# A change to a kernel

A Trainium2 kernel in raw Bass. Each change is traced through the code before it is run; then its result is given, and at the end why.

## The inputs

From the reference program:

~~~python
D_MODEL = 1024
BATCH = 1
SEQ = 128
DEPTH = 2
DEC_BATCH = 1
DEC_SEQ = 128
PAST_LEN = 128
GRID_W = 64
ROPE_THETA = 10000.0
BLOCK_Q = 128
WINDOW = 128
HD = 64
H_A = 8
NOPE_A = 64
ROPE_A = 32
V_A = 64
Q_LORA = 256
KV_LORA = 128
H_B = 8
KVH_B = 2
H_C = 16
KVH_C = 4
AB_IN = Q_LORA + KV_LORA + ROPE_A + H_B * HD + 2 * KVH_B * HD
AB_OUT = H_A * V_A + H_B * HD
C_IN = H_C * HD + 2 * KVH_C * HD
C_OUT = H_C * HD
N_EXPERTS = 16
N_GROUPS = 4
EXPERTS_PER_GROUP = N_EXPERTS // N_GROUPS
TOP_K = 2
D_EXPERT = 512
ALPHA = (2 * DEPTH) ** 0.25
BETA = (8 * DEPTH) ** -0.25
N_EVEN = (DEPTH + 1) // 2
N_ODD = DEPTH // 2
NEG_INF = -1e30
EPS = 1e-6
kernel_name = "hybrid_mla_swa_gqa_moe_diffusion_step"
~~~

The reference program's inputs, by name, type and shape:

~~~text
x_prompt: float32 [1, 128, 1024]
x_sample: float32 [1, 128, 1024]
c: float32 [1, 1024]
cache_mla_ckv: float32 [1, 1, 128, 128]
cache_mla_kpe: float32 [1, 1, 128, 32]
cache_swa_k: float32 [1, 1, 128, 2, 64]
cache_swa_v: float32 [1, 1, 128, 2, 64]
cache_gqa_k: float32 [1, 1, 128, 4, 64]
cache_gqa_v: float32 [1, 1, 128, 4, 64]
c_ctx: float32 [1024]
w_mod: float32 [2, 1024, 6144]
b_mod: float32 [2, 6144]
ln_g: float32 [2, 2, 1024]
ln_b: float32 [2, 2, 1024]
w_in_ab: float32 [1, 1024, 1184]
mla_q_norm: float32 [1, 256]
mla_w_uq: float32 [1, 256, 768]
mla_kv_norm: float32 [1, 128]
mla_w_ukv: float32 [1, 128, 1024]
swa_sink: float32 [1, 8]
w_out_ab: float32 [1, 1024, 1024]
w_in_c: float32 [1, 1024, 1536]
gqa_q_norm: float32 [1, 64]
gqa_k_norm: float32 [1, 64]
w_out_c: float32 [1, 1024, 1024]
router_w: float32 [1024, 16]
router_bias: float32 [16]
exp_w_gate: float32 [2, 16, 1024, 512]
exp_w_up: float32 [2, 16, 1024, 512]
exp_w_down: float32 [2, 16, 512, 1024]
~~~

## The kernel

This version passes the check below. Parts that the changes do not touch are left out, as marked.

~~~python
from contextlib import ExitStack
import numpy as np
import concourse.bass as bass
from concourse import mybir
F32 = mybir.dt.float32
I32 = mybir.dt.int32
ALU = mybir.AluOpType
ACT = mybir.ActivationFunctionType
AX = mybir.AxisListType
P = 128
G = 2
D = 1024
KD = D // P
DEPTH = 2
# ... lines 15 to 17 left out
ALPHA = (2 * DEPTH) ** 0.25
HD = 64
Q_LORA, KV_LORA, ROPE_A, NOPE_A = 256, 128, 32, 64
QK_A = NOPE_A + ROPE_A
H_B, KVH_B = 8, 2
H_C, KVH_C = 16, 4
Z_CKV = Q_LORA
Z_KPE = Z_CKV + KV_LORA
Z_QB = Z_KPE + ROPE_A
Z_KB = Z_QB + H_B * HD
Z_VB = Z_KB + KVH_B * HD
AB_IN = Z_VB + KVH_B * HD
Z_KC = H_C * HD
Z_VC = Z_KC + KVH_C * HD
C_IN = Z_VC + KVH_C * HD
N_EXP, N_GRP, PER_GRP, F_EXP = 16, 4, 4, 512
SLOTS = 64
N_PAIR = N_EXP // 2
N_CHUNKS = G * P // SLOTS
HALF = 512
BLK = 4096
# ... lines 39 to 45 stand in the diff
LN_ROW = 32
def shape_constants():
    t = np.zeros((P, C_COLS), np.float32)
# ... lines 49 to 55 left out
            t[l * N_MOD + c, C_BIAS + 32 * l + 2 * c:C_BIAS + 32 * l + 2 * c + 2] = 1.0
    t[:, C_IOTA:C_IOTA + SLOTS] = np.arange(SLOTS)
# ... lines 58 to 63 stand in the diff
        row, col = (i // GRID_W).astype(np.float32), (i % GRID_W).astype(np.float32)
        ang = np.concatenate([row[:, None] * inv, col[:, None] * inv], axis=-1)
        t[:, cc:cc + width // 2] = np.cos(ang)
        t[:, cs:cs + width // 2] = np.sin(ang)
    return t
def plan_blocks():
# ... lines 70 to 81 stand in the diff
        for heads in ([(0, 1, 2, 3)] if g == 0 else [(0, 1), (2, 3)]):
            units.append((len(units), kind, g, kv, heads))
    for pair in range((KVH_B if layer == 0 else KVH_C) // 2):
# ... lines 85 to 109 left out
def unit_chunks(layer, unit):
    _, kind, g, kv, heads = unit
    base = (4 if layer == 0 else 0) if kind == "gqa" else 0
    return [base + 2 * kv + heads[i] // 2 for i in range(0, len(heads), 2)]
class Turns:
    def __init__(self):
        self.count = [0] * 8
        self.at = {}
    def use(self, key, bank, n=1):
        assert key not in self.at
        self.at[key] = (bank, self.count[bank])
        self.count[bank] += n
def plan_turns():
# ... lines 123 to 126 left out
    for l in range(DEPTH):
        for s in range(2):
# ... lines 129 to 131 left out
            if s == 0:
# ... lines 133 to 153 left out
                for step in attention_steps(l):
# ... lines 155 to 165 left out
                    elif name == "va":
                        t.use(step, 6)
            else:
                t.use(("logits", l), 0)
# ... lines 170 to 194 stand in the diff
                    t.use(("modT", 0, 1), 5)
            for i, key in enumerate([(0, 0), (1, 0), (0, 1), (1, 1)]):
# ... lines 197 to 200 left out
class Chain:
    def __init__(self, eng, sem):
        self.eng, self.sem, self.n, self.off = eng, sem, 0, 0
    def then(self, ins):
        self.n += 1
        ins.then_inc(self.sem, 1)
        self.eng.wait_ge(self.sem, self.off + self.n)
def hybrid_backbone(nc, i_, o_):
    turn = plan_turns()
    order = plan_blocks()
# ... lines 211 to 217 stand in the diff
        def sem(name):
            return ctx.enter_context(nc.semaphore(name))
# ... lines 220 to 223 left out
        const = sb("const", C_COLS)
# ... lines 225 to 252 left out
        wsel = sb("wsel", 32)
        wden = sb("wden", 2)
# ... lines 255 to 260 stand in the diff
        ab = sb("ab", 64)[:].rearrange("p (s a g k) -> p s a g k", s=2, a=2, g=G)
        sc1 = sb("sc1", 2 * KD)[:].rearrange("p (g k) -> p g k", g=G)
        arena = sb("arena", 10176)
        bank = [ctx.enter_context(nc.psum_tensor(f"bank{b}", [P, HALF], F32)) for b in range(8)]
        filled = [sem(f"filled{b}") for b in range(8)]
        drained = [sem(f"drained{b}") for b in range(8)]
        blk_ready = [sem(f"blk_ready{s}") for s in range(RING)]
        blk_free = sem("blk_free")
# ... lines 269 to 281 left out
        s_dve_e = sem("dve_expert_order")
# ... lines 283 to 293 left out
        s_lnT = sem("ln_columns_ready")
        s_affe = sem("affinity_exp")
# ... lines 296 to 301 stand in the diff
            "piece0", "piece1", "used", "oh", "xe", "xeT", "e", "hid", "tp", "hp", "ye", "y", "pool", "dve")}
            for l in range(DEPTH)]
        def cst(c, n, rows_=P):
            return const[0:rows_, c:c + n]
        ident = cst(C_ID, P)
        tri = cst(C_TRI, P)
        ones = cst(C_ONE, P)
        def ar(off, n):
            return arena[:, off:off + n]
        hT = ar(0, G * D).rearrange("p (g k t) -> p g k t", g=G, k=KD)
        xn = ar(2048, G * D).rearrange("p (g d) -> p g d", g=G)
        hr = ar(2048, G * D).rearrange("p (g d) -> p g d", g=G)
        gcopy = ar(0, G * D).rearrange("p (g d) -> p g d", g=G)
# ... lines 315 to 330 left out
        kcT = ar(o1, 768).rearrange("p (j t) -> p j t", j=2)
        cache_kc, cache_vc = ar(o1 + 768, 256), ar(o1 + 1024, 256)
# ... lines 333 to 338 stand in the diff
        ye_sb = ar(7168, D)
        e_sb, s_sb, hid, t_sb = (ar(8192 + 256 * i, 256) for i in range(4))
        hp = ar(9216, 768)
# ... lines 342 to 345 left out
        def block_ap(n):
# ... lines 347 to 353 stand in the diff
            return filled[b], (t + 1 if e is None else e + (t + 1))
        def saved(key, e=None):
            b, t = turn[key]
            return drained[b], (t + 1 if e is None else e + (t + 1))
        def room(eng, key, e=None):
            b, t = turn[key]
            if e is not None:
                eng.wait_ge(drained[b], e + t)
            elif t > 0:
# ... lines 363 to 372 stand in the diff
            return drained[turn[key][0]], 1
        def pb(key):
            return bank[turn[key][0]]
# ... lines 376 to 390 left out
        def kTa(group, b):
            return ar(HALF * b, HALF) if group % 2 == 0 else z[0][:, b, Z_QB:Z_KB]
# ... lines 393 to 398 stand in the diff
        def _(sp):
            def load_block(n):
                kind, l, b = order[n]
                dst = block_ap(n)
                if n >= RING:
                    sp.wait_ge(blk_free, n - RING + 1)
# ... lines 405 to 407 left out
                elif kind == "win":
                    c0, c1 = WIN[l][b]
# ... lines 410 to 417 left out
            def load_pair(l, j, i=None):
                n = exp_n[l] + 6 * j
                e = l * N_EXP + 2 * j if i is None else i * 6 + (l * N_EXP + 2 * j)
                for t, (src, a) in enumerate(((w_gate, 0), (w_up, 0), (w_gate, 1), (w_up, 1), (w_down, 0), (w_down, 1))):
                    m = n + t - RING + 1
                    sp.wait_ge(blk_free, m if i is None else i * 18 + m)
                    dst = block_ap(n + t)
                    if src is w_down:
                        dst = dst.rearrange("p (k c) -> p k c", k=4)
# ... lines 427 to 459 left out
            for n in range(exp_n[0]):
# ... lines 461 to 464 left out
                if n == 6:
                    for dst, name in ((qn_b, "mla_q_norm"), (kvn_b, "mla_kv_norm"), (sink_b, "swa_sink"),
                                      (cqn_b, "gqa_q_norm"), (ckn_b, "gqa_k_norm")):
                        sp.dma_start(dst[:], i_[name][0].partition_broadcast(P)).then_inc(s_load, 16)
# ... lines 469 to 472 left out
                    sp.dma_start(cache_kb, i_["cache_swa_k"][0, 0].rearrange("t h c -> t (h c)")).then_inc(s_cache, 16)
# ... lines 474 to 480 stand in the diff
            for g, name in enumerate(("y_prompt", "y_sample")):
                for hf in range(2):
                    if g == 0:
                        sp.wait_ge(s_xnew, 4 * DEPTH - 1 + hf)
                    else:
                        sp.wait_ge(*saved(("ln", DEPTH - 1, 1, 1, hf)))
                    cols = slice(hf * HALF, (hf + 1) * HALF)
                    sp.dma_start(o_[name][0][:, cols], x[:, g, cols]).then_inc(s_out, 16)
            sp.wait_ge(s_out, 16 * 10)
        @block.tensor
        def _(pe):
# ... lines 492 to 724 left out
            def gates(l, s):
                pe.wait_ge(*saved(("mod", l, 1 + s)))
                for g in range(G):
                    for hf in range(2):
                        mod_row(("gate", l, s, g, hf), l, 3 * s + 2, g, hf)
            def ln_rows(l, s, free=0):
# ... lines 731 to 735 left out
                if (l, s) == (0, 0):
                    pe.wait_ge(*saved(("mod", 0, 2)))
                    mod_columns(0, 1)
                ln_row(("ln", l, s, 1, 1), l, s, 1, 1)
            def route(l):
                key = ("logits", l)
                room(pe, key)
                for g in range(G):
                    pe.wait_ge(*saved(("hT", l, 1, g, 0)))
                    pe.wait_ge(*saved(("hT", l, 1, g, 1)))
                    for k in range(KD):
                        mm = nc.tensor.matmul(pb(key)[:, g * N_EXP:(g + 1) * N_EXP], hT[:, g, k, :], rw[:, k, :],
# ... lines 748 to 758 stand in the diff
                out = pb(key)
                nc.tensor.matmul(out[:, 0:32], tri, chosen[:], start=True, stop=False, skip_group_check=True)
                nc.tensor.matmul(out[:, 16:32], ones, chosen[:, 0:16], start=False, stop=True, skip_group_check=True)
                nc.tensor.matmul(out[:, 64:80], ones, chosen[:, 0:16], start=False, stop=False, skip_group_check=True)
                nc.tensor.matmul(out[:, 64:80], ones, chosen[:, 16:32], start=False, stop=True,
                                 skip_group_check=True).then_inc(*fill(key))
                if l == 0:
                    modulation(1, 0)
            def gather(out, onehot, chunks, width):
                for i, k in enumerate(chunks):
                    for g in range(G):
                        mm = nc.tensor.matmul(out[:, i * width:(i + 1) * width], hr[:, g, k * P:(k + 1) * P],
                                              onehot[:, g, 0:width],
                                              start=(g == 0), stop=(g == 1))
                return mm
            def turn_hidden(out):
# ... lines 775 to 801 stand in the diff
                n = exp_n[l] + 6 * j
# ... lines 803 to 846 stand in the diff
                            mm = nc.tensor.matmul(pb(key)[SLOTS * a:SLOTS * (a + 1), :], hp[:, c:c + SLOTS],
                                                  block_ap(n + 4 + a)[:, kf * D + hf * HALF:
                                                                          kf * D + (hf + 1) * HALF],
                                                  start=(kf == 0), stop=(kf == 3))
                    mm.then_inc(*fill(key))
# ... lines 852 to 859 stand in the diff
                pair(l, 0)
                with pe.Fori(0, 2) as i:
# ... lines 862 to 873 stand in the diff
                most = pe.value_load(over[0:1, 0:1], min_val=0, max_val=G * P)
                with pe.If(most > SLOTS):
                    for g in range(G):
                        for hf in range(2):
                            pe.wait_ge(*saved(("gate", l, 1, g, hf)))
                            pe.wait_ge(*full(("y", l, 1, g, hf)))
                    pe.sem_inc(o["used"], 2)
# ... lines 881 to 947 left out
        def _(dve):
# ... lines 949 to 1058 left out
                ch.then(V.tensor_reduce(mx[b][:, 0:nh], pb(("S", l, u))[:].rearrange("p (h k) -> p h k", h=nh),
                                        AX.X, ALU.max))
# ... lines 1061 to 1068 left out
            def unit_normalise(l, unit):
                u, kind, g, kv, heads = unit
# ... lines 1071 to 1078 left out
            def attention(l):
                units = attention_units(l)
                for step in attention_steps(l):
# ... lines 1082 to 1091 left out
                    elif name == "qa":
                        dve.wait_ge(*full(step))
                        V.tensor_copy(qa.rearrange("p h c -> p (h c)"), pb(step)[:, 0:4 * QK_A]).then_inc(*drain(step))
                        if u >= 2:
                            dve.wait_ge(*saved(step))
                            v = qa[:, :, NOPE_A:QK_A].rearrange("p h (a c) -> p h a c", a=2)
                            rotate(v, cst(C_COSA, 16), cst(C_SINA, 16), qa_cos, qa_sin).then_inc(s_qa, 1)
                    elif name == "va":
                        n = 256 * (1 + u // 2)
                        dve.wait_ge(*full(step))
                        V.tensor_copy(va[u % 2][:, 0:n], pb(step)[:, 0:n]).then_inc(*drain(step))
            def layer_norm(l, s):
                def add_up(g, hf):
                    cols = slice(hf * HALF, (hf + 1) * HALF)
                    key, upd = ("y", l, s, g, hf), xn[:, g, cols]
                    dve.wait_ge(*full(key))
# ... lines 1108 to 1114 stand in the diff
                        ch.then(last)
                        ch.then(V.bn_aggr(bnmv[:, g, :], bnst[:, g].rearrange("p h s -> p (h s)")))
                        V.tensor_scalar(ss[:, g:g + 1], bnmv[:, g, 1:2], EPS, None, ALU.add).then_inc(s_stat, 1)
                def normal(g):
                    dve.wait_ge(s_rstd, root(("ln", l, s, g)))
                    V.tensor_scalar(xn[:, g, :], x[:, g, :], bnmv[:, g, 0:1], rstd[:, g:g + 1], ALU.subtract,
                                    ALU.mult).then_inc(s_xn, 1)
# ... lines 1122 to 1134 left out
                for g in range(G):
                    for hf in range(2):
                        cols = slice(hf * HALF, (hf + 1) * HALF)
# ... lines 1138 to 1160 left out
            def route(l):
# ... lines 1162 to 1197 left out
                w2 = wsel[:].rearrange("p (g e) -> p g e", g=G)
# ... lines 1199 to 1202 left out
                dve.wait_ge(*full(("pos", l)))
                out = pb(("pos", l))
                ch.then(V.tensor_tensor(pg[:, 0:2, :], w2, out[:, 0:32].rearrange("p (g e) -> p g e", g=G), ALU.add))
# ... lines 1206 to 1228 stand in the diff
                most = dve.value_load(over[0:1, 0:1], min_val=0, max_val=G * P)
                with dve.If(most > SLOTS):
                    with dve.Fori(0, n_over) as s:
# ... lines 1232 to 1234 left out
                        V.tensor_copy(ye_ov, bank[7][:]).then_inc(o["ye"], 1)
# ... lines 1236 to 1259 left out
        def _(act):
            A = nc.scalar
            def copy_out(key, dst, src=None):
                act.wait_ge(*full(key))
                A.activation(dst, pb(key)[:] if src is None else src, ACT.Copy).then_inc(*drain(key))
            def modulated(l, s):
                t = 2 * l + s
                act.wait_ge(s_ab, t + 1)
                for g in range(G):
                    for q in range(2 - g):
                        key = ("hT", l, s, g, q)
                        act.wait_ge(*full(key))
                        for k in range(4 * q, 4 * q + 4):
                            ins = A.activation(hT[:, g, k, :], pb(key)[:, (k - 4 * q) * P:(k - 4 * q + 1) * P],
                                               ACT.Identity, bias=ab[:, t % 2, 1, g, k:k + 1],
                                               scale=ab[:, t % 2, 0, g, k:k + 1])
                        ins.then_inc(*drain(key))
            def projected(l):
                for b, (c0, c1) in enumerate(WIN[l]):
                    for g in range(G):
                        key = ("z", l, b, g)
                        dst, src = z[l][:, g, c0:c1], pb(key)[:, 0:c1 - c0]
                        if (l, b) in ((0, 1), (1, 0), (1, 1)):
                            dst = dst.rearrange("p (j v c) -> p j v c", j=4, v=2)
                            src = src.rearrange("p (v j c) -> p j v c", j=4, v=2)
                        copy_out(key, dst, src)
            def unit_exp(l, unit):
                u, kind, g, kv, heads = unit
                b, nh = u % 2, len(heads)
                nk = HALF // nh
                scale = (QK_A if kind == "mla" else HD) ** -0.5
# ... lines 1291 to 1314 left out
            def gates(l, s):
                for g in range(G):
                    for hf in range(2):
                        copy_out(("gate", l, s, g, hf), gcopy[:, g, hf * HALF:(hf + 1) * HALF])
            def route(l):
                key = ("logits", l)
                act.wait_ge(*full(key))
                A.activation(aff[:], pb(key)[:, 0:32], ACT.Exp, scale=-1.0).then_inc(*drain(key))
                for g in range(G):
                    rows_ = hr[:, g, :].rearrange("p (k m) -> p m k", k=KD)
# ... lines 1325 to 1349 stand in the diff
                        pair(l, j, i)
                pair(l, N_PAIR - 1)
            def overflow(l):
# ... lines 1353 to 1355 left out
                with act.If(most > SLOTS):
                    with act.Fori(0, n_over) as s:
                        act.wait_ge(o["xe"], s + 1)
                        A.activation(xeT[0][:, 0:HALF], bank[5][:], ACT.Copy).then_inc(o["xeT"], 1)
# ... lines 1360 to 1365 left out
            for l in range(DEPTH):
# ... lines 1367 to 1376 left out
                if l == 0:
# ... lines 1378 to 1388 left out
                    act.dma_start(o_["new_mla_kpe"][0, 0], zp[:, Z_KPE:Z_QB]).then_inc(s_out, 16)
                    copy_out(("krT",), krT[NOPE_A:QK_A, :], pb(("krT",))[NOPE_A:QK_A, 0:384])
                else:
# ... lines 1392 to 1395 left out
                    for g in range(G):
                        for b in range(3):
                            act.wait_ge(*saved(("z", 1, b, g)))
# ... lines 1399 to 1406 stand in the diff
                    act.dma_start(o_["new_gqa_k"][0, 0].rearrange("t h c -> t (h c)"),
# ... lines 1408 to 1414 left out
                route(l)
# ... lines 1416 to 1422 stand in the diff
        @block.gpsimd
        def _(pool):
            Q = nc.gpsimd
            def inverse_root(key, c0, c1):
                n = root(key)
                pool.wait_ge(s_stat, n)
                Q.tensor_tensor(rstd[:, c0:c1], ss[:, c0:c1], mhalf[:, c0:c1], ALU.pow).then_inc(s_rstd, 1)
            def rope_keys():
                pool.wait_ge(*saved(("krT",)))
                for group in range(4):
                    g = group // 2
                    nk = P * (1 + g)
                    for b in range(1 + g):
                        pool.wait_ge(*full(("kn", group, b)))
# ... lines 1437 to 1439 left out
            def onehots(dst, a, copies, step):
# ... lines 1441 to 1447 stand in the diff
                                               cur[:, 2 + g, a:a + 1], ALU.is_equal, ALU.mult)
                return last
            def slots(l, p, j):
                Q.tensor_copy(cur, pg[:, :, bass.ds(p * 2, 2)] if not isinstance(p, int) else
                              pg[:, :, 2 * p:2 * p + 2]).then_inc(s_pool, 1)
                pool.wait_ge(s_pool, p + (N_PAIR * l + 1))
# ... lines 1454 to 1461 stand in the diff
                pool.wait_ge(*saved(("pos", l)))
                with pool.Fori(0, 2) as i:
                    for j in range(3):
# ... lines 1465 to 1470 stand in the diff
                most = pool.value_load(over[0:1, 0:1], min_val=0, max_val=G * P)
                with pool.If(most > SLOTS):
                    pool.wait_ge(*full(("tp", l), N_EXP - 1))
                    with pool.Fori(0, N_EXP) as e:
                        for c in range(N_CHUNKS - 1):
                            s = e * (N_CHUNKS - 1) + c
                            Q.tensor_copy(cur[:, :, 0], pg[:, :, e]).then_inc(o["pool"], 1)
                            pool.wait_ge(o["pool"], s * 2 + 1)
                            pool.sem_inc(s_tick, 1)
# ... lines 1480 to 1526 left out
~~~

## The check

Each version is built for the chip and then run in the instruction-level simulator with its race detector on. The run must end, and the outputs must be finite and agree with the reference within bounds. A version can fail by a data race, a semaphore race, a deadlock, NaN or inf, wrong values, a read of memory that it has not written, or a refusal by the build. The simulator fills memory that was never written with NaN and refuses most reads of bytes that still belong to an earlier tile. The race detector takes semaphore waits and drains, with what follows from them, as order. Queue order serves between TensorE's matmuls and transposes, except in the row-tile case below; on another engine it does not order a compute instruction's write after an earlier compute instruction's read, whatever the distance. It also counts as data races, when nothing orders them, two engines on one PSUM bank and 32-partition quadrant, reads included; two matmuls from different row tiles of one tiling mode into one bank and quadrant; and two Pool instructions in which different Q7 cores both read or both write the same 16 partitions, the cores being counted from each operand's start partition. A wait on an engine's compute instruction covers its earlier compute instructions. Most reads of SBUF or PSUM bytes last written under another tensor's name are refused, padding included.

## Change 1, to the kernel above

~~~diff
--- before.py
+++ after.py
@@ -39,7 +39,8 @@
 RING = 9
 C_ID, C_TRI, C_ONE, C_SEL, C_BIAS, C_IOTA, C_PRIO, C_LOW, C_COSA, C_SINA, C_COSB, C_SINB = (
     0, 128, 256, 384, 416, 480, 544, 548, 564, 580, 596, 628)
-C_COLS = 660
+C_FIRST = 660
+C_COLS = 676
 SMALL_LOADS = 7 * 16
 N_MOD = 6 * D // HALF
 MOD_PIECES = (range(0, 4), range(4, 8), range(8, 12))
@@ -58,6 +59,7 @@
     t[:, C_PRIO:C_PRIO + N_GRP] = N_GRP - np.arange(N_GRP)
     low = (np.arange(PER_GRP)[None, :] < np.arange(PER_GRP)[:, None])
     t[:, C_LOW:C_LOW + PER_GRP * PER_GRP] = low.reshape(1, -1)
+    t[:, C_FIRST:C_FIRST + N_EXP] = SLOTS * np.arange(N_EXP) + 1
     for width, cc, cs in ((ROPE_A, C_COSA, C_SINA), (HD, C_COSB, C_SINB)):
         n_freq = width // 4
         inv = (1.0 / (ROPE_THETA ** (np.arange(n_freq, dtype=np.float32) / n_freq))).astype(np.float32)
@@ -70,12 +72,18 @@
     order = [("mod", 0, c) for c in MOD_PIECES[0]] + [("win", 0, b) for b in range(3)]
     order += [("mod", 0, c) for c in MOD_PIECES[1]] + [("wout", 0, 1), ("lora", 0, 0), ("wout", 0, 0)]
     order += [("mod", 0, c) for c in MOD_PIECES[2]] + [("mod", 1, c) for c in MOD_PIECES[0]]
-    order += [("exp", 0, b) for b in range(3 * N_EXP)]
-    order += [("mod", 1, c) for c in MOD_PIECES[1]] + [("win", 1, b) for b in range(5)]
+    order += [("exp", 0, b) for b in range(3 * N_EXP)] + [("back", 0, 0)]
+    order += [("mod", 1, c) for c in MOD_PIECES[1]] + [("win", 1, b) for b in range(len(WIN[1]))]
     order += [("mod", 1, c) for c in MOD_PIECES[2]] + [("wout", 1, b) for b in range(2)]
-    order += [("exp", 1, b) for b in range(3 * N_EXP)]
+    order += [("exp", 1, b) for b in range(3 * N_EXP)] + [("back", 1, 0)]
     return order
-WIN = {0: [(0, Z_QB), (Z_QB, Z_KB), (Z_KB, AB_IN)], 1: [(0, 512), (512, 1024), (1024, 1280), (1280, 1408), (1408, C_IN)]}
+def plan_landed(order):
+    total, landed = [0] * RING, []
+    for n, (kind, _, _) in enumerate(order):
+        total[n % RING] += {"lora": 32, "back": 0}.get(kind, 16)
+        landed.append(total[n % RING])
+    return landed
+WIN = {0: [(0, Z_QB), (Z_QB, Z_KB), (Z_KB, AB_IN)], 1: [(0, 512), (512, 1024), (1024, 1280), (1280, C_IN)]}
 def attention_units(layer):
     units = []
     def add(kind, g, kv):
@@ -170,25 +178,22 @@
                 for g in range(G):
                     for q in range(2):
                         t.use(("hr", l, g, q), (1, 2, 3, 1)[2 * g + q])
-                for g in range(G):
-                    for hf in range(2):
-                        t.use(("y", l, 1, g, hf), 2 * g + hf)
                 t.use(("pos", l), 7)
                 if l == 0:
                     t.use(("mod", 1, 0), 4)
                     t.use(("modT", 1, 0), 6)
-                t.use(("gu", l), 4, N_EXP)
-                for pair in range(N_PAIR):
-                    for h in range(2):
-                        t.use(("xe", l, pair, h), 5)
-                    if pair > 0:
-                        t.use(("ye1", l, pair - 1), 5)
-                t.use(("ye1", l, N_PAIR - 1), 5)
+                for a in range(2):
+                    t.use(("gu", l, a), 4 * (1 - a), N_PAIR)
+                    t.use(("xe", l, a), 5 - 4 * a, N_PAIR)
+                    t.use(("ye", l, a), 7 - 5 * a, N_PAIR)
                 t.use(("tp", l), 6, N_EXP)
-                t.use(("ye0", l), 7, N_PAIR)
-            for g in range(G):
-                for hf in range(2):
-                    t.use(("gate", l, s, g, hf), 4 + 2 * hf)
+                t.use(("ohT", l), 3)
+            for i, (g, hf) in enumerate(((0, 0), (0, 1), (1, 0), (1, 1))):
+                t.use(("gate", l, s, g, hf), 4 + 2 * hf if s == 0 else (3, 5, 1, 3)[i])
+            if s == 1:
+                for g in range(G):
+                    for hf in range(2):
+                        t.use(("y", l, 1, g, hf), g + 2 * hf)
             if l == 0:
                 t.use(("mod", s, 2 - s), 5)
                 if s == 0:
@@ -211,7 +216,11 @@
     index = {}
     for n, b in enumerate(order):
         index.setdefault(b, n)
+    landed = plan_landed(order)
     lora_n = index[("lora", 0, 0)]
+    expert_rows = [nc.dram_tensor(f"expert_rows{l}", (N_EXP * SLOTS, D), F32, kind="Internal").ap()
+                   for l in range(DEPTH)]
+    row_pairs = [r.rearrange("(q p) c -> q p c", p=P) for r in expert_rows]
     with ExitStack() as ctx:
         def sb(name, cols, dt=F32):
             return ctx.enter_context(nc.sbuf_tensor(name, [P, cols], dt))
@@ -255,6 +264,9 @@
         pg = sb("pg", 64)[:].rearrange("p (r e) -> p r e", e=N_EXP)
         cur = sb("cur", 8)[:].rearrange("p (r a) -> p r a", a=2)
         cmax = sb("cmax", 1)
+        spot = sb("spot", 4)
+        spot_i = sb("spot_i", 4, I32)
+        share = sb("share", 4)
         over = sb("over", 1, I32)
         lnT_flat = sb("lnT", 64)[:]
         lnT = lnT_flat.rearrange("p (q w t h) -> p t w h q", q=4, w=2, t=2 * DEPTH)
@@ -296,6 +308,10 @@
         s_ch = sem("experts_chosen")
         s_over = sem("overflow_flag")
         s_oh = sem("onehot_ready")
+        s_stored = sem("expert_rows_stored")
+        s_spot = sem("row_numbers_ready")
+        s_back = sem("expert_rows_back")
+        s_taken = sem("expert_rows_taken")
         s_ge = sem("gate_exp_ready")
         s_out = sem("outputs_written")
         ov = [{n: sem(f"ov{l}_{n}") for n in (
@@ -333,6 +349,8 @@
         oT_odd = [ar(o1 + 1280 + 256 * b, 256) for b in range(2)]
         sq = ar(0, 2560).rearrange("p (g h c) -> p g h c", g=G, c=HD)
         rk_gt, rk_eq = ar(9216, 128), ar(9344, 128)
+        sp_in, sp_at, sp_eq = (ar(9472 + 32 * i, 32).rearrange("p (g e) -> p g e", g=G)[:, :, 0:N_EXP - 2]
+                               for i in range(3))
         ov_w = [ar(5504 + 1024 * b, 1024) for b in range(2)]
         oh = [ar(HALF * b, HALF).rearrange("p (g c) -> p g c", g=G) for b in range(3)]
         xeT = [ar(4096 + D * b, D) for b in range(3)]
@@ -347,7 +365,7 @@
             s = n % RING
             return ring[:, s * BLK:(s + 1) * BLK]
         def got(n, i=None):
-            v = 16 * (n // RING + 1) + (16 if n % RING == lora_n % RING and n >= lora_n else 0)
+            v = landed[n]
             return blk_ready[n % RING], (v if i is None else i * 16 + v)
         def full(key, e=None):
             b, t = turn[key]
@@ -363,10 +381,6 @@
                 eng.wait_ge(drained[b], t)
         def root(key):
             return ROOTS.index(key) + 1
-        def in_loop5(value, key, i):
-            return value(key, None if i is None else i * 9)
-        def room5(eng, key, i):
-            room(eng, key, None if i is None else i * 9)
         def fill(key):
             return filled[turn[key][0]], 1
         def drain(key):
@@ -393,6 +407,8 @@
         qTa = [v.rearrange("p (h t) -> p h t", h=4) for v in (ar(1024, HALF), block_ap(lora_n)[:, 2560:3072])]
         va = [ar(1536, HALF), block_ap(lora_n)[:, 3072:3584]]
         exp_n = [index[("exp", l, 0)] for l in range(DEPTH)]
+        back_n = [index[("back", l, 0)] for l in range(DEPTH)]
+        back = [block_ap(n).rearrange("p (g r d) -> p g r d", g=G, r=2) for n in back_n]
         n_over = (N_CHUNKS - 1) * N_EXP
         block = ctx.enter_context(nc.Block())
         @block.sync
@@ -474,7 +490,7 @@
                     sp.dma_start(cache_vb, i_["cache_swa_v"][0, 0].rearrange("t h c -> t (h c)")).then_inc(s_cache, 16)
             load_experts(0)
             overflow(0)
-            for n in range(exp_n[0] + 3 * N_EXP, exp_n[1]):
+            for n in range(back_n[0] + 1, exp_n[1]):
                 load_block(n)
             load_experts(1)
             overflow(1)
@@ -748,11 +764,6 @@
                                               start=(g == 0 and k == 0), stop=(k == KD - 1), skip_group_check=True)
                 mm.then_inc(*fill(key))
                 turn_back(l)
-                for g in range(G):
-                    for hf in range(2):
-                        room(pe, ("y", l, 1, g, hf))
-                        nc.tensor.matmul(pb(("y", l, 1, g, hf))[:], tri[:, 0:1].to_broadcast([P, P]),
-                                         const[:, 0:HALF], start=True, stop=False, skip_group_check=True)
                 key = ("pos", l)
                 room(pe, key)
                 pe.wait_ge(s_ch, l + 1)
@@ -775,27 +786,33 @@
                 for c in range(2):
                     mm = nc.tensor.transpose(out[:, c * P:(c + 1) * P], hid[:, c * P:(c + 1) * P], ident)
                     yield mm
-            def turn_onehots(out, gated):
-                for g in range(G):
-                    mm = nc.tensor.transpose(out[:, 256 + g * P:256 + (g + 1) * P], gated[:, g, P:2 * P], ident)
-                return mm
-            def gate_up(l, a, n, i, e, b):
-                room(pe, ("gu", l), e)
+            def turn_onehots(l, gated):
+                room(pe, ("ohT", l))
+                for g in range(G):
+                    mm = nc.tensor.transpose(pb(("ohT", l))[:, g * P:(g + 1) * P], gated[:, g, P:2 * P], ident)
+                mm.then_inc(*fill(("ohT", l)))
+            def gate_up(l, a, n, i, p, b, free):
+                key = ("gu", l, a)
+                room(pe, key, p)
                 pe.wait_ge(*got(n, i))
                 pe.wait_ge(*got(n + 1, i))
                 s0 = n % RING
                 w = ring[:, s0 * BLK:(s0 + 2) * BLK].rearrange("p (w k f) -> p w k f", w=2, k=KD)
                 for k in range(KD):
                     for hf in range(2):
-                        mm = nc.tensor.matmul(pb(("gu", l))[SLOTS * hf:SLOTS * (hf + 1), :],
+                        mm = nc.tensor.matmul(pb(key)[SLOTS * hf:SLOTS * (hf + 1), :],
                                               xeT[b][:, k * P + SLOTS * a:k * P + SLOTS * (a + 1)],
                                               w[:, :, k, hf * 256:(hf + 1) * 256], start=(k == 0), stop=(k == KD - 1))
-                mm.then_inc(*fill(("gu", l)))
-            def spread_pair(l, hf, last=False):
-                for g in range(G):
-                    yield nc.tensor.matmul(pb(("y", l, 1, g, hf))[:], hp[:, HALF + g * P:HALF + (g + 1) * P],
-                                           ye_sb[:, hf * HALF:(hf + 1) * HALF], start=False, stop=last,
-                                           skip_group_check=True)
+                        if free and (k, hf) == (0, 0):
+                            mm.then_inc(blk_free, 2)
+                mm.then_inc(*fill(key))
+            def hidden_turned(l, a, p):
+                room(pe, ("tp", l), p * 2 + a)
+                pe.wait_ge(*saved(("gu", l, a), p))
+                for q, mm in enumerate(turn_hidden(pb(("tp", l)))):
+                    if (a, q) == (0, 0):
+                        mm.then_inc(blk_free, 2)
+                mm.then_inc(*fill(("tp", l)))
             def pair(l, j, i=None):
                 last = i is None and j == N_PAIR - 1
                 p = j if i is None else i * 3 + j
@@ -803,44 +820,31 @@
                 ri = None if i is None else i * 2
                 first = i is None and j == 0
                 b = j % 3
-                pe.wait_ge(*in_loop5(saved, ("xe", l, j, 0), i))
-                pe.wait_ge(*in_loop5(saved, ("xe", l, j, 1), i))
                 for a in range(2):
-                    e = p * 2 + a
-                    gate_up(l, a, n + 2 * a, ri, e, b)
-                    if not first:
-                        if a == 0:
-                            pe.wait_ge(*saved(("ye0", l), p - 1))
-                        else:
-                            pe.wait_ge(*in_loop5(saved, ("ye1", l, j - 1), i))
-                        for q, mm in enumerate(spread_pair(l, a)):
-                            if (a, q) == (0, 0):
-                                mm.then_inc(blk_free, 2)
-                    if not last:
-                        if a == 0:
-                            pe.wait_ge(s_oh, p + (N_PAIR * l + 2))
-                        room5(pe, ("xe", l, j + 1, a), i)
-                        gather(pb(("xe", l, 0, 0)), oh[(j + 1) % 3], range(4 * a, 4 * a + 4), P
-                               ).then_inc(*fill(("xe", l, 0, 0)))
-                    room(pe, ("tp", l), e)
-                    pe.wait_ge(*saved(("gu", l), e))
-                    for q, mm in enumerate(turn_hidden(pb(("tp", l)))):
-                        if q == 0:
-                            mm.then_inc(blk_free, 2)
-                        if (a, q) == (0, 1):
-                            mm.then_inc(*fill(("tp", l)))
-                turn_onehots(pb(("tp", l)), oh[b]).then_inc(*fill(("tp", l)))
+                    pe.wait_ge(*saved(("xe", l, a), p))
+                for a in range(2):
+                    gate_up(l, a, n + 2 * a, ri, p, b, free=a == 1 or not first)
+                hidden_turned(l, 0, p)
+                if last:
+                    turn_onehots(l, oh[b])
+                    gates(l, 1)
+                    hidden_turned(l, 1, p)
+                else:
+                    pe.wait_ge(s_oh, p + (N_PAIR * l + 2))
+                    ahead = oh[(j + 1) % 3]
+                    room(pe, ("xe", l, 0), p + 1)
+                    gather(pb(("xe", l, 0)), ahead, range(0, 4), P).then_inc(*fill(("xe", l, 0)))
+                    room(pe, ("xe", l, 1), p + 1)
+                    gather(pb(("xe", l, 1)), ahead, range(4, 6), P)
+                    hidden_turned(l, 1, p)
+                    gather(pb(("xe", l, 1))[:, 2 * P:4 * P], ahead, range(6, 8), P).then_inc(*fill(("xe", l, 1)))
                 pe.wait_ge(*saved(("tp", l), p * 2))
                 pe.wait_ge(*saved(("tp", l), p * 2 + 1))
                 pe.wait_ge(*got(n + 4, ri))
                 pe.wait_ge(*got(n + 5, ri))
                 for hf in range(2):
-                    if hf == 0:
-                        room(pe, ("ye0", l), p)
-                        key = ("ye0", l)
-                    else:
-                        room5(pe, ("ye1", l, j), i)
-                        key = ("ye1", l, 0)
+                    key = ("ye", l, hf)
+                    room(pe, key, p)
                     for kf in range(4):
                         for a in range(2):
                             c = 256 * a + (kf % 2) * P + (kf // 2) * SLOTS
@@ -852,8 +856,8 @@
             def experts(l):
                 pe.wait_ge(s_oh, N_PAIR * l + 1)
                 for h in range(2):
-                    room(pe, ("xe", l, 0, h))
-                    gather(pb(("xe", l, 0, h)), oh[0], range(4 * h, 4 * h + 4), P).then_inc(*fill(("xe", l, 0, h)))
+                    room(pe, ("xe", l, h), 0)
+                    gather(pb(("xe", l, h)), oh[0], range(4 * h, 4 * h + 4), P).then_inc(*fill(("xe", l, h)))
                 if l == 0:
                     pe.wait_ge(*saved(("mod", 1, 0)))
                     mod_columns(1, 0)
@@ -862,12 +866,17 @@
                     for j in range(1, 4):
                         pair(l, j, i)
                 pair(l, N_PAIR - 1)
-                gates(l, 1)
+                pe.wait_ge(*saved(("ohT", l)))
                 for hf in range(2):
-                    pe.wait_ge(*(saved(("ye0", l), N_PAIR - 1) if hf == 0 else saved(("ye1", l, N_PAIR - 1))))
-                    for g, mm in enumerate(spread_pair(l, hf, True)):
-                        mm.then_inc(*fill(("y", l, 1, g, hf)))
-                pe.sem_inc(blk_free, 2)
+                    pe.wait_ge(*saved(("ye", l, hf), N_PAIR - 1))
+                    for g in range(G):
+                        key = ("y", l, 1, g, hf)
+                        room(pe, key)
+                        nc.tensor.matmul(pb(key)[:], hp[:, HALF + g * P:HALF + (g + 1) * P],
+                                         ye_sb[:, hf * HALF:(hf + 1) * HALF], start=True, stop=True,
+                                         skip_group_check=True).then_inc(*fill(key))
+                pe.wait_ge(s_taken, l + 1)
+                pe.sem_inc(blk_free, 3)
             def overflow(l):
                 o = ov[l]
                 pe.wait_ge(s_over, l + 1)
@@ -1108,7 +1117,8 @@
                     dve.wait_ge(*saved(("gate", l, s, g, hf)))
                     V.tensor_tensor(upd, pb(key)[:], gcopy[:, g, cols], ALU.mult).then_inc(*drain(key))
                     dve.wait_ge(*saved(key))
-                    ch.then(V.scalar_tensor_tensor(out=x[:, g, cols], in0=x[:, g, cols], scalar=ALPHA, in1=upd,
+                    ch.then(V.scalar_tensor_tensor(out=x[:, g, cols], in0=x[:, g, cols],
+                                                   scalar=ALPHA if s == 0 else 1.0, in1=upd,
                                                    op0=ALU.mult, op1=ALU.add))
                     last = V.bn_stats(bnst[:, g, hf, :], x[:, g, cols])
                     if hf == 1:
@@ -1206,23 +1216,74 @@
                 V.tensor_reduce(cmax[:], out[:, 64:80], AX.X, ALU.max).then_inc(*drain(("pos", l)))
                 dve.wait_ge(*saved(("pos", l)))
                 V.tensor_copy(over[:], cmax[:]).then_inc(s_over, 1)
-            def hidden(gu, order_sem, base, done):
+            def row_numbers(l):
+                first = cst(C_FIRST, N_EXP - 2).unsqueeze(1).to_broadcast([P, G, N_EXP - 2])
+                at, w = pg[:, 0:2, 0:N_EXP - 2], pg[:, 2:4, 0:N_EXP - 2]
+                k2 = spot[:].rearrange("p (g r) -> p g r", g=G)
+                w2 = share[:].rearrange("p (g r) -> p g r", g=G)
+                V.tensor_tensor(sp_at, at, first, ALU.add)
+                ch.then(V.tensor_scalar(sp_in, at, float(SLOTS), None, ALU.is_lt))
+                ch.then(V.tensor_tensor(sp_at, sp_at, sp_in, ALU.mult))
+                V.tensor_tensor(sp_in, sp_in, w, ALU.mult)
+                V.tensor_reduce(k2[:, :, 0], sp_at, AX.X, ALU.max)
+                ch.then(V.tensor_reduce(k2[:, :, 1], sp_at, AX.X, ALU.add))
+                ch.then(V.tensor_tensor(k2[:, :, 1], k2[:, :, 1], k2[:, :, 0], ALU.subtract))
+                for r in range(2):
+                    ch.then(V.tensor_tensor(sp_eq, sp_at, k2[:, :, r:r + 1].to_broadcast([P, G, N_EXP - 2]),
+                                            ALU.is_equal))
+                    ch.then(V.tensor_tensor(sp_eq, sp_eq, sp_in, ALU.mult))
+                    ch.then(V.tensor_reduce(w2[:, :, r], sp_eq, AX.X, ALU.add))
+                ch.then(V.tensor_scalar(spot[:], spot[:], -1.0, 0.0, ALU.add, ALU.max))
+                V.tensor_copy(spot_i[:], spot[:]).then_inc(s_spot, 1)
+            def rows_taken(l):
+                dve.wait_ge(s_back, 64 * (l + 1))
+                for g in range(G):
+                    r0, r1 = back[l][:, g, 0], back[l][:, g, 1]
+                    ch.then(V.tensor_scalar(r0, r0, share[:, 2 * g:2 * g + 1], None, ALU.mult))
+                    ch.then(V.scalar_tensor_tensor(out=r0, in0=r1, scalar=share[:, 2 * g + 1:2 * g + 2], in1=r0,
+                                                   op0=ALU.mult, op1=ALU.add))
+                for g in range(G):
+                    r0 = back[l][:, g, 0]
+                    for hf in range(2):
+                        dve.wait_ge(*saved(("gate", l, 1, g, hf)))
+                    ch.then(V.tensor_tensor(r0, r0, gcopy[:, g], ALU.mult))
+                    last = V.scalar_tensor_tensor(out=x[:, g], in0=x[:, g], scalar=ALPHA, in1=r0,
+                                                  op0=ALU.mult, op1=ALU.add)
+                    if g == 0:
+                        ch.then(last)
+                    else:
+                        last.then_inc(s_taken, 1)
+                        dve.wait_ge(s_taken, l + 1)
+            def hidden(gu, order_sem, base, done, turned=None):
                 V.tensor_scalar(s_sb, e_sb, 1.0, None, ALU.add).then_inc(order_sem, 1)
                 dve.wait_ge(order_sem, base + 1)
                 V.reciprocal(s_sb, s_sb).then_inc(order_sem, 1)
                 dve.wait_ge(order_sem, base + 2)
                 V.tensor_tensor(t_sb, gu[:, 0:256], s_sb, ALU.mult).then_inc(order_sem, 1)
                 dve.wait_ge(order_sem, base + 3)
+                if turned is not None:
+                    dve.wait_ge(*turned)
                 V.tensor_tensor(hid, t_sb, gu[:, 256:512], ALU.mult).then_inc(*done)
+            def both_hidden(l, p):
+                for a in range(2):
+                    dve.wait_ge(s_ge, p * 2 + (N_EXP * l + a + 1))
+                    hidden(pb(("gu", l, a)), s_dve_e, p * 6 + 3 * (N_EXP * l + a), drain(("gu", l, a)),
+                           full(("tp", l), p * 2) if a else None)
+            def first_half_out(l, p):
+                dve.wait_ge(*full(("ye", l, 0), p))
+                V.tensor_copy(ye_sb[:, 0:HALF], pb(("ye", l, 0))[:]).then_inc(*drain(("ye", l, 0)))
             def experts(l):
                 if l == 0:
                     mod_ab(1, 0)
-                with dve.Fori(0, N_PAIR) as p:
-                    for a in range(2):
-                        dve.wait_ge(s_ge, p * 2 + (N_EXP * l + a + 1))
-                        hidden(pb(("gu", l)), s_dve_e, p * 6 + 3 * (N_EXP * l + a), drain(("gu", l)))
-                    dve.wait_ge(*full(("ye0", l), p))
-                    V.tensor_copy(ye_sb[:, 0:HALF], pb(("ye0", l))[:]).then_inc(*drain(("ye0", l)))
+                row_numbers(l)
+                both_hidden(l, 0)
+                first_half_out(l, 0)
+                with dve.Fori(0, N_PAIR - 2) as i:
+                    both_hidden(l, i + 1)
+                    dve.wait_ge(s_stored, i * 16 + 16 * ((N_PAIR - 1) * l + 1))
+                    first_half_out(l, i + 1)
+                both_hidden(l, N_PAIR - 1)
+                rows_taken(l)
             def overflow(l):
                 o = ov[l]
                 dve.wait_ge(s_over, l + 1)
@@ -1325,25 +1386,47 @@
                     for q in range(2):
                         copy_out(("hr", l, g, q), rows_[:, 64 * q:64 * q + 64, :],
                                  pb(("hr", l, g, q))[:].rearrange("p (m k) -> p m k", k=KD))
-            def gate_exp(l, e):
-                act.wait_ge(*full(("gu", l), e))
-                A.activation(e_sb, pb(("gu", l))[:, 0:256], ACT.Exp, scale=-1.0).then_inc(s_ge, 1)
+            def gate_exp(l, a, p):
+                act.wait_ge(*full(("gu", l, a), p))
+                if a == 1:
+                    act.wait_ge(*saved(("gu", l, 0), p))
+                A.activation(e_sb, pb(("gu", l, a))[:, 0:256], ACT.Exp, scale=-1.0).then_inc(s_ge, 1)
+            def hidden_out(l, a, p):
+                act.wait_ge(*full(("tp", l), p * 2 + a))
+                A.activation(hp[:, 256 * a:256 * a + 256], pb(("tp", l))[:, 0:256], ACT.Copy).then_inc(*drain(("tp", l)))
+            def gathered(l, h, p, b):
+                act.wait_ge(*full(("xe", l, h), p))
+                A.activation(xeT[b][:, h * HALF:(h + 1) * HALF], pb(("xe", l, h))[:], ACT.Copy).then_inc(*drain(("xe", l, h)))
+            def half_out(l, hf, p):
+                act.wait_ge(*full(("ye", l, hf), p))
+                A.activation(ye_sb[:, hf * HALF:(hf + 1) * HALF], pb(("ye", l, hf))[:], ACT.Copy
+                             ).then_inc(*drain(("ye", l, hf)))
             def pair(l, j, i=None):
                 p = j if i is None else i * 3 + j
-                for a in range(2):
-                    gate_exp(l, p * 2 + a)
-                    if not (i is None and j == N_PAIR - 1):
-                        act.wait_ge(*in_loop5(full, ("xe", l, j + 1, a), i))
-                        A.activation(xeT[(j + 1) % 3][:, a * HALF:(a + 1) * HALF], pb(("xe", l, 0, 0))[:],
-                                     ACT.Copy).then_inc(*drain(("xe", l, 0, 0)))
-                    act.wait_ge(*full(("tp", l), p * 2 + a))
-                    n = 256 * (1 + a)
-                    A.activation(hp[:, 256 * a:256 * a + n], pb(("tp", l))[:, 0:n], ACT.Copy).then_inc(*drain(("tp", l)))
-                act.wait_ge(*in_loop5(full, ("ye1", l, j), i))
-                A.activation(ye_sb[:, HALF:D], pb(("ye1", l, 0))[:], ACT.Copy).then_inc(*drain(("ye1", l, 0)))
+                last = i is None and j == N_PAIR - 1
+                gate_exp(l, 0, p)
+                gate_exp(l, 1, p)
+                hidden_out(l, 0, p)
+                if last:
+                    copy_out(("ohT", l), hp[:, HALF:HALF + 256], pb(("ohT", l))[:, 0:256])
+                    gates(l, 1)
+                    hidden_out(l, 1, p)
+                    act.wait_ge(s_stored, 16 * (N_PAIR - 1) * (l + 1))
+                    for hf in range(2):
+                        half_out(l, hf, p)
+                else:
+                    gathered(l, 0, p + 1, (j + 1) % 3)
+                    hidden_out(l, 1, p)
+                    gathered(l, 1, p + 1, (j + 1) % 3)
+                    if not (i is None and j == 0):
+                        act.wait_ge(s_stored, p * 16 + 16 * (N_PAIR - 1) * l)
+                    half_out(l, 1, p)
+                    for hf in range(2):
+                        act.wait_ge(*saved(("ye", l, hf), p))
+                    act.dma_start(row_pairs[l][p], ye_sb).then_inc(s_stored, 16)
             def experts(l):
                 for h in range(2):
-                    copy_out(("xe", l, 0, h), xeT[0][:, h * HALF:(h + 1) * HALF])
+                    gathered(l, h, 0, 0)
                 pair(l, 0)
                 with act.Fori(0, 2) as i:
                     for j in range(1, 4):
@@ -1399,8 +1482,7 @@
                         A.activation(sq[:, g].rearrange("p h c -> p (h c)"), z[1][:, g, 0:Z_VC],
                                      ACT.Square).then_inc(s_sq, 1)
                     zp = z[1][:, 0, :]
-                    for b in (3, 4):
-                        act.wait_ge(*saved(("z", 1, b, 0)))
+                    act.wait_ge(*saved(("z", 1, 3, 0)))
                     act.dma_start(o_["new_gqa_v"][0, 0].rearrange("t h c -> t (h c)"),
                                   zp[:, Z_VC:C_IN]).then_inc(s_out, 16)
                     act.wait_ge(s_zfin, 3)
@@ -1416,7 +1498,6 @@
                 if l == 0:
                     copy_out(("mod", 1, 0), mods[1][:])
                 experts(l)
-                gates(l, 1)
                 overflow(l)
                 if l == 0:
                     modulated(1, 0)
@@ -1441,7 +1522,7 @@
                 iota = cst(C_IOTA, SLOTS)
                 c0 = SLOTS * a
                 for g in range(G):
-                    Q.tensor_scalar(dst[:, g, c0:c0 + SLOTS], iota, cur[:, g, a:a + 1], None, ALU.is_equal)
+                    last = Q.tensor_scalar(dst[:, g, c0:c0 + SLOTS], iota, cur[:, g, a:a + 1], None, ALU.is_equal)
                     for d in range(copies):
                         c = c0 + step + SLOTS * d
                         last = Q.tensor_scalar(dst[:, g, c:c + SLOTS], iota, cur[:, g, a:a + 1],
@@ -1454,8 +1535,9 @@
                 b, t = turn[("tp", l)]
                 pool.wait_ge(filled[b], p * 2 + (t - 4))
                 pool.sem_inc(s_tick, 1)
-                onehots(oh[j % 3], 0, 1, P)
-                onehots(oh[j % 3], 1, 1, P).then_inc(s_oh, 1)
+                gated = 1 if j == N_PAIR - 1 else 0
+                onehots(oh[j % 3], 0, gated, P)
+                onehots(oh[j % 3], 1, gated, P).then_inc(s_oh, 1)
                 pool.wait_ge(s_oh, p + (N_PAIR * l + 1))
                 pool.sem_inc(s_tick, 1)
             def experts(l):
@@ -1465,6 +1547,15 @@
                         slots(l, i * 3 + j, j)
                 for p in (6, 7):
                     slots(l, p, p)
+                pool.wait_ge(s_stored, 16 * (N_PAIR - 1) * (l + 1))
+                pool.wait_ge(blk_free, back_n[l] - RING + 1)
+                pool.wait_ge(s_spot, l + 1)
+                for g in range(G):
+                    for r in range(2):
+                        c = 2 * g + r
+                        Q.indirect_dma_start(back[l][:, g, r], None, expert_rows[l],
+                                             bass.IndirectOffsetOnAxis(ap=spot_i[:, c:c + 1], axis=0)
+                                             ).then_inc(s_back, 16)
             def overflow(l):
                 o = ov[l]
                 pool.wait_ge(s_over, l + 1)
~~~

### Trace

1. Hunks in order.
   - Constants: `C_FIRST` at 660, `C_COLS` 676, filled with 64e+1.
   - `plan_blocks`: a "back" block after each layer's experts, `WIN[1]` cut from five blocks to four, `plan_landed` added.
   - `plan_turns`: gu in banks 4/0, xe in 5/1, ye in 7/2, tp in 6, ohT in 3, gates of s=1 in 3,5,1,3, y in g+2hf.
   - New DRAM `expert_rows`, small tiles `spot`, `spot_i`, `share`, four semaphores, and arena views `sp_in/sp_at/sp_eq`.
   - `got` reads `landed`. SP skips the back block.
   - PE: zero-opening of y removed; `gate_up`, `hidden_turned`, `pair` and the tail rewritten.
   - DVE: `row_numbers`, `rows_taken`, new `hidden` waits, ALPHA replaced by 1.0 for s=1.
   - ACT: pair order, row store DMA, gates moved into the last pair.
   - Pool: gated one-hots only for pair 7, four indirect gathers.

2. Ring arithmetic. 4+3+4+3+4+4 = 22, so `exp_n[0]`=22 and `back_n[0]`=70. Then 71+4+4+4+2 = 85, the same start as the old 70+4+5+4+2. Pair starts mod 9 are 4, 1, 7, and their n+2 are 6, 3, 0. None is 8, so the two-block view in `gate_up` never runs off the ring. `back_n[1]`=133.

3. Do load counts survive a block with no load? Block 70 is slot 7. The next block there, 79, gets landed[61]+16, since "back" adds 0. The slot of lora (12, slot 3) gets 32 once. In the loops 18 blocks add 32, and `got(n, i*2)` adds 32 per trip. Consistent.

4. Does `blk_free` still add up? Pair 0 gives 2 (`a == 1`) + 2 (`(a, q) == (0, 0)`) = 4. Pairs 1 to 7 give 6 each. The tail gives 3: two down blocks and the back block. Total 4+42+3 = 49 = 48+1. Each increment sits on a matmul after the last reader of the freed blocks, and matmuls complete in program order. The tail `sem_inc` is a sequencer instruction, but it stands behind waits on `saved(("ye", l, hf), N_PAIR - 1)` and `s_taken`.

5. Can the gathers hit live weights? Pool waits for `back_n[l] - RING + 1` = 62, meaning blocks 0..61 are free. Block 61 is slot 7, the fourth of pair 6. It is counted at 58+4 = 62, from `hidden_turned(l, 0, 6)`. Block 79, the next in slot 7, needs 71, which only the tail supplies after `s_taken`.

6. PSUM turns. Bank 3: hr, ohT, gate(0,0), gate(1,1), y(1,1). Bank 1: hr twice, xe1 ×8, gate(1,0), y(1,0). Bank 5: xe0 ×8, gate(0,1). Bank 0: logits, gu1 ×8, y(0,0). Bank 2: hr, ye1 ×8, y(0,1). PE issues in that order. ACT in the last pair runs ohT copy, gates, `hidden_out(1)`, matching PE's `turn_onehots`, `gates`, `hidden_turned(1)`. The room line of `mod_row` is left out, yet its key takes a turn as before.

7. A loop trip, p=1. PE waits for both xe, fills banks 4 and 0, and transposes a=0 after `saved(("gu", l, 0), p)`. ACT does exp 0, then exp 1 after `saved(("gu", l, 0), p)`, so `e_sb` is not overwritten early. DVE writes `hid` for a=1 only after `full(("tp", l), p * 2)`. For a=0 of p=2, is `hid` still being transposed? Its wait on `s_ge` needs ACT's exp, issued after ACT waited for tp 2p+1, so that read is over. `t_sb` rides the same chain.

8. `xe` 1 gets chunks 4,5, then 6,7 after tp. The single increment is on the second part. Each chunk's g=0/g=1 pair stays adjacent, so `start` clearing the bank's bits harms nothing. ACT order (hidden 0, gathered 0, hidden 1, gathered 1) equals PE's order; no cycle.

9. `hp` is rewritten for p+1 by `hidden_out(0)`. ACT first passed `full(("ye", l, 1), p)`, behind all readers of hp for p. `xeT` rotates over three slots, and the last reader (pair p-2) is past.

10. `ye_sb` and the store. ACT waits for both saved halves, then stores pair p. DVE for p=1, l=0 waits s_stored ≥ 16; the last trip (i=5, p=6) waits 96. ACT waits p·16. So one store is in flight at a time, and intermediate DMA counts cannot mix. The Trainium skill's DMA page warns that two DMAs sharing a semaphore may fill each other's count; here each issue follows a wait for the previous total. For l=1, bases are 112: p=1 waits 128, and pair 0 follows ACT's earlier wait for 112. Pair 7 waits 112 or 224, then ACT overwrites both halves.

11. Deadlock at the end? Pool needs seven stores, all from pairs 0..6. DVE finishes `both_hidden(7)` before `rows_taken`. PE can finish pair 7 and y without DVE beyond that, since ACT drains the ye halves, and then waits `s_taken`. `rows_taken` needs gates, copied by ACT already in pair 7. No loop closes.

12. `gcopy` (0..2048) overlaps `oh` (0..1536). ACT writes it inside pair 7. The wait is `full(gate)`, issued by PE after `turn_onehots(l, oh[b])` with b=1 and after all gathers. Pool's last one-hot was awaited through s_oh in pair 6. Ordered.

13. One-hot reuse: tp still fills twice per pair. Pool's `p * 2 + (t - 4)` means both tp fills of pair p-3 are done, and its gather happened before them. For j=7 `gated` is 1 and fills [128:256]; pairs 0..6 never read those columns. With `copies` 0, `last` is the iota instruction, so it is defined.

14. `sp_*` occupy 9472..9568, inside hp columns 256..352. ACT writes those in `hidden_out(1, 0)`, which depends on DVE's hidden after `row_numbers`; every sp operation there is covered by a `ch.then` wait. The two unwaited ops are followed by covered ones before their results are used.

15. Values. A chosen slot gives 64e+1+pos ≤ 896; max and sum-minus-max split the two. With none or one chosen, k=0 matches zeros, whose `sp_in` is 0, so share is 0 and row 0 is finite. Rows reach 895, all stored (pair p writes 128p..128p+127). This rests on unchosen positions being ≥ 64; a negative mark would break it. The lines building `w2` are left out, so that stays open.

16. Sum: `rows_taken` sets x = ALPHA·x + gate·rows, and `layer_norm` adds gate·y with 1.0. y holds pair 7 plus overflow; its matmul has `start=True`, so later additions accumulate. ALPHA is applied once.

17. `spot_i` is read by the DMAs after `s_spot`. Four gathers give 64, and DVE waits 64(l+1). The destination is SBUF fp32 starting at partition 0, with int32 indices; the gather is on GpSimd. Added space is about a hundred bytes per partition.

18. `WIN[1]` block 3 is 256 columns, 2048 of 4096 in its block, and the V output waits for z(1,3,0). The PE and DVE users of z blocks are left out.

19. Forecast: no certain fault appears. The riskiest new access is the gather into the live ring, closed by `pool.wait_ge(blk_free, back_n[l] - RING + 1)`. Residual risk lies in the unseen mark of unchosen positions and unseen users of the old fifth window. A pass is expected.

Verdict before the run: it passes the check (chance of passing: 80 in 100).

### Result

The version failed with a data race.

~~~text
RaceCondition: Single-core race (core 0)
READ(arena) without proper synchronization with prior op WRITE(arena) which is Activation instruction #107, but this READ is only synchronized with Activation instructions through #106.
Prior Instruction I-4789 : ACT Activation wait:S[filled2]>=5 out=[dt.float32@arena_set+2112:[[10176, 128], [1, 64], [128, 8]]] in=[dt.float32@bank2_set:[[512, 128], [1, 512]], 0, 1, 0] func=ActivationFunctionType.Copy  update:S[drained2]++1
Current Instruction I-1456 :  PE Matmult wait:S[drained5]>=12 out=[dt.float32@bank5_set:[[512, 128], [1, 128]]] in=[dt.float32@arena_set:[[10176, 128], [1, 128]], dt.float32@arena_set+2048:[[10176, 128], [1, 128]]] start_tensor_calc=True stop_tensor_calc=False tile_size=(128, 128) tile_position=(0, 0) 
~~~

## Trying a fix

The first gather of `experts(l)` on PE reads `hr` at arena+2048 after the wait drained5>=12. ACT instruction #107, which raises drained2, is the copy of `("hr", 0, 0, 1)` from bank 2 into arena+2112. PE is ordered only through #106, likely the bank 1 copy that bank's second `hr` turn waits for. The deleted zero-opening of y called `room` on banks 0 to 3, so it also waited for all four `hr` copies. Moving xe 0 to bank 5 leaves its `room` without them; banks 1, 2 and 3 are awaited only later. A repair must order every `hr` copy before the first gather. ACT copies (0,0), (0,1), (1,0), (1,1) in that order, so one wait for the last covers all, in both layers and for every later gather.

~~~diff
--- before.py
+++ after.py
@@ -856,4 +856,5 @@
             def experts(l):
                 pe.wait_ge(s_oh, N_PAIR * l + 1)
+                pe.wait_ge(*saved(("hr", l, 1, 1)))
                 for h in range(2):
                     room(pe, ("xe", l, h), 0)
~~~

The new wait needs only ACT's fourth `hr` copy, which depends on the transposes PE has already issued, so it adds no cycle. Its count equals what `room` for xe 1 demands of bank 1, and the next drain there follows a later gather, so no uncounted increment races. The remaining risk is a second fault hidden behind this one: the mark of unchosen positions, left-out users of the fifth window, or arena bytes under the `sp_*` views. Chance of passing: 80 in 100.

The patched version passed the check.

The pass confirms that the lost `hr` wait was the fault that the check reported, though the patched version was not run on a chip. The patch cures it, and the first g=0 matmul now also waits for the g=1 copies. One phrase of the try is false, "Moving xe 0 to bank 5": `t.use(("xe", l, pair, h), 5)` had it there before. That `hr` transposes wait for bank 1's first drain is a guess at left-out lines.

## Why change 1 failed

The deciding rule is in the Trainium skill's "The Big Picture": engines run independently, and only semaphores order them. Before the change the gather already wrote bank 5. What protected its `hr` operand was a side effect of the y-opening's bank waits, not a wait of its own. A chip may therefore read stale columns. That was not run.

The trace in hindsight. No step tested the gather's `hr` operand. Step 1 recorded "zero-opening of y removed" but never listed the waits that left with it. Step 6 counted banks as output slots, and step 8 examined chunks, the `xe` accumulation and ACT's order, so the readiness of `hr` was assumed. Step 19 therefore wrongly expected a pass and placed the remaining risk elsewhere.

The printed diff was enough to raise the question, though the body of `turn_back` is left out and only the run shows that no wait there covers the copies: the deleted `room(pe, ("y", l, 1, g, hf))` had used banks 2g+hf after hr's 1, 2, 3, 1, while the first gather goes to bank 5, as before, which no hr copy drains. No printed wait before it replaces the lost ones.

Step 14 miscounts, without harm. In `row_numbers` three operations on the `sp_*` views have no wait of their own: the add into `sp_at`, the multiply into `sp_in` and the `ALU.max` reduce. Each is followed by a `ch.then` operation before its result is used.

To carry over. When a removed block contains a wait, such as one for the reuse of a PSUM bank, list the earlier work that the wait covered and check that each later access that depends on that work is still ordered after it, directly or through other waits, even where that access's own lines and output bank stay as they were.
